# A change to a kernel

A Trainium2 kernel in raw Bass for eight cores. Each change is traced through the code before it is run; then its result is given, and at the end why.

## The inputs

From the reference program:

~~~python
D_MODEL = 1024
BATCH = 8
SEQ = 4096
DEPTH = 1
DA_HEADS = 4
DA_HEAD_DIM = 64
DA_V_DIM = 2 * DA_HEAD_DIM
DA_WIDTH = DA_HEADS * DA_V_DIM
QK_WIDTH = DA_HEADS * 2 * DA_HEAD_DIM
FT_GROUPS = 4
FT_GROUP_DIM = 128
FT_WIDTH = FT_GROUPS * FT_GROUP_DIM
MIX_WIDTH = DA_WIDTH + FT_WIDTH
IN_PROJ_WIDTH = 2 * QK_WIDTH + DA_WIDTH + FT_WIDTH
D_FF = 2816
CONV_WIDTH = 3
Q_BLOCK = 128
EPS = 1e-6
SUBLN_EPS = 1e-5
def setup_inputs(seed: int = 0) -> dict:
    key = jax.random.key(seed)
    ks = jax.random.split(key, 16)
    f32 = jnp.float32
    nrm = lambda k, shape, s: (jax.random.normal(k, shape, f32) * s)
    return {
        "x": jax.random.normal(ks[0], (BATCH, SEQ, D_MODEL), f32),
        "g_mix": 1.0 + nrm(ks[1], (DEPTH, D_MODEL), 0.02),
        "w_in": nrm(ks[2], (DEPTH, D_MODEL, IN_PROJ_WIDTH), D_MODEL ** -0.5),
        "lambda_q1": nrm(ks[3], (DEPTH, DA_HEAD_DIM), 0.1),
        "lambda_k1": nrm(ks[4], (DEPTH, DA_HEAD_DIM), 0.1),
        "lambda_q2": nrm(ks[5], (DEPTH, DA_HEAD_DIM), 0.1),
        "lambda_k2": nrm(ks[6], (DEPTH, DA_HEAD_DIM), 0.1),
        "g_subln": 1.0 + nrm(ks[7], (DEPTH, DA_V_DIM), 0.02),
        "w_ft": nrm(ks[8], (DEPTH, FT_GROUPS, FT_GROUP_DIM, FT_GROUP_DIM), FT_GROUP_DIM ** -0.5),
        "w_out": nrm(ks[9], (DEPTH, MIX_WIDTH, D_MODEL), MIX_WIDTH ** -0.5),
        "g_ffn": 1.0 + nrm(ks[10], (DEPTH, D_MODEL), 0.02),
        "w_up": nrm(ks[11], (DEPTH, D_MODEL, 2 * D_FF), D_MODEL ** -0.5),
        "w_conv": nrm(ks[12], (DEPTH, CONV_WIDTH, 2 * D_FF), CONV_WIDTH ** -0.5),
        "b_conv": nrm(ks[13], (DEPTH, 2 * D_FF), 0.01),
        "w_down": nrm(ks[14], (DEPTH, D_FF, D_MODEL), D_FF ** -0.5),
        "g_final": 1.0 + nrm(ks[15], (D_MODEL,), 0.02),
    }
~~~

## The kernel

This version passes the check below. Parts that the changes do not touch are left out, as marked.

~~~python
import math
from contextlib import ExitStack
import numpy as np
import concourse.bass as bass
import concourse.mybir as mybir
from concourse.bass_utils import run_bass_kernel_spmd
F32 = mybir.dt.float32
BF16 = mybir.dt.bfloat16
F16 = mybir.dt.float16
I32 = mybir.dt.int32
AF = mybir.ActivationFunctionType
ALU = mybir.AluOpType
AX = mybir.AxisListType
S_LEN = 4096
D = 1024
NT = S_LEN // 128
KC = D // 128
NH = 4
DFF = 2816
NCH = DFF // 128
EPS = 1e-6
SUBLN_EPS = 1e-5
LAMBDA_INIT = 0.8 - 0.6 * math.exp(0.0)
SLOPES = [2.0 ** (-8.0 * (h + 1) / NH) for h in range(NH)]
PI_IN = 3.1415925
FT_NORM = 1.0 / math.sqrt(4096.0 * 128.0)
def build_program():
    nc = bass.Bass("TRN2", target_bir_lowering=False, dynamic_dma_scratch_size=8192)
    def dr(n, shp, dt=F32, kind="ExternalInput"):
        return nc.dram_tensor(n, shp, dt, kind=kind).ap()
# ... lines 31 to 44 left out
    wup_s = nc.dram_tensor("wup_s", [NCH, 128, 2 * KC * 128], BF16).ap()
    wdn_s = nc.dram_tensor("wdn_s", [DFF, D], BF16).ap()
    wout_s = nc.dram_tensor("wout_s", [D, D], BF16).ap()
    y_s = nc.dram_tensor("y_s", [64, 128, 512], BF16).ap()
    SB0 = (nc.sbuf_base + 31) // 32 * 32
    MIX_O, CON_O, QT_O, KT_O, R_O = 0, 65536, 67584, 100352, 133120
    def at(name, shape, dt, off):
        return nc.alloc_sbuf_tensor_at(name, shape, dt, offset=SB0 + off)
    with ExitStack() as st:
        def sem(name):
            return st.enter_context(nc.semaphore(name))
        mixT = at("mixT", [128, 8, S_LEN], BF16, MIX_O)
        ident = at("ident", [128, 128], BF16, CON_O)
        gsub = at("gsub", [128, 128], F32, CON_O + 256)
        wcv = at("wcv", [128, 4, 2 * NCH], F32, CON_O + 768)
        lams = at("lams", [128, 8], F32, CON_O + 1472)
        nbias = at("nbias", [128, 1], F32, CON_O + 1504)
        ssF = at("ssF", [128, 8], F32, CON_O + 1536)
        ssE = at("ssE", [128, 4], F32, CON_O + 1568)
        ssq = at("ssqA", [128, 4], F32, CON_O + 1600)
        rden = at("rden", [128, 8], F32, CON_O + 1632)
        ssb = at("ssb", [128, 4], F32, CON_O + 1664)
        R2f = at("R2f", [128, 4], F32, CON_O + 1696)
        fpm = at("fpm", [128, NH, 2, 4], F32, CON_O + 1728)
        T2 = at("T2", [128, 64], BF16, CON_O + 1856)
        R2 = at("R2", [128, 4], I32, CON_O + 1984)
        win_sb = mixT[:, 0:4, :].rearrange("p a (b n) -> p (a b) n", n=2048)
        QT = at("QT", [128, NH, S_LEN], BF16, QT_O)
        KT = at("KT", [128, NH, S_LEN], BF16, KT_O)
        VA = at("VA", [128, NT, NH, 129], BF16, R_O)
        colb = at("colb", [128, NH, 60], F32, R_O + 33024)
        Bt = at("Bt", [128, NH, 2, 256], F16, R_O + 33984)
        ident16 = at("ident16", [128, 128], F16, R_O + 38080)
        G = at("G", [128, 4, 256], BF16, R_O + 38336)
        Qp = at("Qp", [128, 2, 2, 512], BF16, R_O + 73152)
        X_O, H_O, E_O = R_O + 40384, R_O + 56768, R_O + 77248
        NX = 3
        xt = [at("xt%d" % i, [128, D], F32, X_O + 4096 * i) for i in range(NX)]
        gmix = at("gmix", [128, D], F32, X_O + 12288)
        hT = [at("hT%d" % i, [128, KC, 512], BF16, H_O + 8192 * i) for i in range(2)]
        xn = [at("xn%d" % i, [128, D], BF16, E_O + 2048 * i) for i in range(2)]
        Di = at("Di", [128, 2, 256], I32, E_O + 4096)
        lamt = at("lamt", [128, 4, 64], F32, E_O + 6144)
        row_i = at("row_i", [128, 64], I32, E_O + 7168)
        row = at("row", [128, 64], F32, E_O + 7424)
# ... lines 90 to 101 left out
        WC = at("WC", [128, 256], F32, QT_O + 2 * 8192 + 7168)
# ... lines 103 to 105 left out
        PH = [at("PH%d" % i, [128, 8, 128], I32, X_O + 4096 * i) for i in range(4)]
        MB = at("MB", [128, 64, 128], BF16, H_O)
# ... lines 108 to 116 left out
        xn2 = [at("xn2_%d" % i, [128, D], BF16, QT_O + 28672 + 2048 * i) for i in range(2)]
        x1 = at("x1", [128, NX1, D], F32, KT_O)
        gffn = at("gffn", [128, D], F32, KT_O + 28672)
        Wdn = at("Wdn", [128, NCH, D], BF16, R_O)
        aT = at("aT", [128, NCH, 512], BF16, R_O + 45056)
        tgv = [at("tgv%d" % i, [128, 2, 2, 256], F32, R_O + 67584 + 4096 * i) for i in range(3)]
        gfin = at("gfin", [128, D], F32, R_O + 79872)
        junkF = at("junkF", [128, D], BF16, R_O + 83968)
        pt = st.enter_context(nc.psum_tensor("pt", [128, 1024], BF16))
        pa = st.enter_context(nc.psum_tensor("pa", [128, 1024], F32))
        pb = st.enter_context(nc.psum_tensor("pb", [128, 1024], F32))
        pc = st.enter_context(nc.psum_tensor("pc", [128, 1536], F32))
        N_CONST = 5 * 16
        SC128 = 2.0 * PI_IN / 128.0
        SC64 = 2.0 * PI_IN / 64.0
        SC4096 = 2.0 * PI_IN / 4096.0
        s_wupc, s_wdnc, s_woutc, s_wcv = sem("w_upcast"), sem("w_dncast"), sem("w_outcast"), sem("w_conv")
        s_wd, s_wo, s_gffn, s_gfin = sem("w_dn"), sem("w_out"), sem("w_gffn"), sem("w_gfin")
        s_proj, s_evA, s_evD, s_vev, s_xnA = sem("a_proj"), sem("a_evA"), sem("a_evD"), sem("a_vev"), sem("a_xn")
        s_phs, s_ph, s_MB, s_G = sem("d_phs"), sem("d_ph"), sem("d_MB"), sem("d_G")
        s_qz, s_qp, s_qk, s_exp = sem("b_qz"), sem("b_qp"), sem("b_qk"), sem("b_exp")
        s_ptf, s_pte = sem("b_ptf"), sem("b_pte")
        s_yst = [sem("d_yst%d" % i) for i in range(2)]
        s_y2 = [sem("d_y2_%d" % i) for i in range(3)]
        def evicted(n):
            sp, oi = divmod(n, 12)
            if on_scalar(oi):
                return s_evA, 4 * sp + oi // 2 + 1
            return s_evD, 8 * sp + (oi // 2 + 1 if oi < 8 else oi - 8 + 5)
        def on_scalar(oi):
            return oi < 8 and oi % 2 == 0
        NSP = NT // 4
        s_iota0, s_iotaB, s_iotaF, s_const, s_lam, s_lame = sem("a_iota"), sem("a_iotaB"), sem("a_iotaF"), sem("a_const"), sem("a_lam"), sem("a_lame")
        s_pre, s_prep, s_sin, s_wfs, s_gm2 = sem("a_pre"), sem("a_prep"), sem("a_sin"), sem("a_wfs"), sem("a_gm2")
        def phases(e, c):
            if c == 0:
                e.wait_ge(s_xnA, NT)
            if c >= 4:
                e.wait_ge(s_MB, c - 3)
            for i in range(8):
                e.scalar_tensor_tensor(out=PH[c % 4][:, i, :], in0=kp[:], scalar=row[:, 8 * c + i:8 * c + i + 1], in1=offt[:], op0=ALU.mult, op1=ALU.add).then_inc(s_phs, 1)
            e.wait_ge(s_phs, 8 * (c + 1))
            e.tensor_single_scalar(out=PH[c % 4][:], in_=PH[c % 4][:], scalar=4095, op=ALU.bitwise_and).then_inc(s_ph, 1)
        def sines(e, c):
            e.wait_ge(s_ph, c + 1)
            e.activation(out=MB[:, 8 * c:8 * c + 8, :], in_=PH[c % 4][:], func=AF.Sin, scale=SC4096, bias=nbias[:, 0:1]).then_inc(s_MB, 1)
        def projection():
            s_x = [sem("a_x%d" % i) for i in range(NX)]
            s_win = [sem("a_win%d" % i) for i in range(4)]
            s_gm = sem("a_gm")
            s_ident = sem("a_ident")
            s_sq, s_var, s_ln, s_rstd = sem("a_sq"), sem("a_var"), sem("a_ln"), sem("a_rstd")
            s_tr, s_hT, s_v = sem("a_tr"), sem("a_hT"), sem("a_v")
            def a_sync(e):
                def load_x(t):
                    if t >= NX:
                        e.wait_ge(s_xnA, t - NX + 1)
                    e.dma_start(out=xt[t % NX][:], in_=x_d[t * 128:(t + 1) * 128, :]).then_inc(s_x[t % NX], 16)
# ... lines 175 to 219 left out
            def a_tensor(e):
                e.wait_ge(s_ident, 1)
                for sp in range(NSP + 1):
                    for tt in range(4):
                        t = sp * 4 + tt
                        if sp < NSP:
# ... lines 226 to 228 left out
                            for kc in range(KC):
                                ins = e.transpose(pt[:, kc * 128:(kc + 1) * 128], xn[t % 2][:, kc * 128:(kc + 1) * 128], ident[:])
                            ins.then_inc(s_tr, 1)
                        if sp > 0:
# ... lines 233 to 265 left out
            def a_scalar(e):
                def statistics(t):
                    c = t % 4
                    e.wait_ge(s_x[t % NX], 16 * (t // NX + 1))
                    if t >= 4:
                        e.wait_ge(s_xnA, t - 3)
                    if t >= 2:
                        e.wait_ge(s_tr, t - 1)
                    e.activation(out=xn[t % 2][:], in_=xt[t % NX][:], func=AF.Square, accum_out=ssq[:, c:c + 1]).then_inc(s_sq, 1)
                    e.wait_ge(s_var, t + 1)
                    e.activation(out=ssq[:, c:c + 1], in_=ssq[:, c:c + 1], func=AF.Ln).then_inc(s_ln, 1)
                    e.wait_ge(s_ln, t + 1)
                    e.activation(out=ssq[:, c:c + 1], in_=ssq[:, c:c + 1], func=AF.Exp, scale=-0.5).then_inc(s_rstd, 1)
                statistics(0)
                for sp in range(NSP + 1):
                    for tt in range(4):
# ... lines 282 to 284 left out
                        if t == 20:
                            e.wait_ge(s_lam, 4)
                            e.activation(out=lams[:, 2:4], in_=lams[:, 0:2], func=AF.Exp).then_inc(s_lame, 1)
                        if t == 26:
                            e.wait_ge(s_prep, 18)
                            for half in range(2):
                                e.activation(out=WC[:, half * 128:(half + 1) * 128], in_=ci2[:, half, :], func=AF.Sin, scale=SC128, bias=nbias[:, 0:1]).then_inc(s_sin, 1)
                            e.activation(out=T2[:], in_=t2_i[:], func=AF.Sin, scale=SC64, bias=nbias[:, 0:1]).then_inc(s_sin, 1)
                        if t == 21:
                            e.wait_ge(s_pre, 1)
                            for h in range(NH):
                                for q in range(2):
                                    e.activation(out=fpm[:, h, q, :], in_=R2f[:], func=AF.Exp, scale=SLOPES[h] * (1 if q == 0 else -1))
                        if sp < NSP:
                            e.wait_ge(s_tr, t + 1)
                            if tt == 0 and sp >= 2:
                                e.wait_ge(s_proj, 12 * (sp - 1))
                            e.activation(out=hT[sp % 2][:, :, tt * 128:(tt + 1) * 128], in_=pt[:].rearrange("p (k n) -> p k n", k=KC), func=AF.Copy).then_inc(s_hT, 1)
                        if sp > 0:
                            for oi in range(tt * 3, tt * 3 + 3):
                                n = (sp - 1) * 12 + oi
                                if on_scalar(oi):
                                    e.wait_ge(s_proj, n + 1)
                                    dst = (QT, KT)[oi // 4]
                                    e.activation(out=dst[:, oi % 4, (sp - 1) * 512:sp * 512], in_=pc[:, n % 3 * 512:(n % 3 + 1) * 512], func=AF.Copy).then_inc(s_evA, 1)
                                    if sp == NSP:
                                        sines(e, oi // 2)
            def a_vector(e):
                def scaled(t):
                    c = t % 4
                    e.wait_ge(s_sq, t + 1)
                    e.tensor_scalar(out=ssq[:, c:c + 1], in0=ssq[:, c:c + 1], scalar1=1.0 / D, scalar2=EPS, op0=ALU.mult, op1=ALU.add).then_inc(s_var, 1)
                    e.wait_ge(s_rstd, t + 1)
                    if t >= 2:
                        e.wait_ge(s_tr, t - 1)
                    e.scalar_tensor_tensor(out=xn[t % 2][:], in0=xt[t % NX][:], scalar=ssq[:, c:c + 1], in1=gmix[:], op0=ALU.mult, op1=ALU.mult).then_inc(s_xnA, 1)
                def constants(part):
                    if part == 0:
# ... lines 323 to 359 left out
                        e.tensor_scalar(out=offc[:, 2:3], in0=ricol[:], scalar1=-16.0, scalar2=48.0, op0=ALU.mult, op1=ALU.add).then_inc(s_prep, 1)
                    elif part == 15:
                        e.wait_ge(s_prep, 13)
                        e.tensor_single_scalar(out=ci2[:, 0, :], in_=ci2[:, 0, :], scalar=127, op=ALU.bitwise_and).then_inc(s_prep, 1)
                        e.tensor_scalar(out=offt[:, 0:64], in0=kp[:, 0:64], scalar1=0.0, scalar2=offc[:, 0:1], op0=ALU.mult, op1=ALU.add).then_inc(s_prep, 1)
                        e.tensor_scalar(out=offt[:, 64:128], in0=kp[:, 64:128], scalar1=0.0, scalar2=offc[:, 1:2], op0=ALU.mult, op1=ALU.add).then_inc(s_prep, 1)
                        e.tensor_scalar(out=t2_i[:], in0=t2_i[:], scalar1=p64[:, 0:1], scalar2=offc[:, 2:3], op0=ALU.mult, op1=ALU.add).then_inc(s_prep, 1)
                    elif part == 17:
                        e.wait_ge(s_prep, 17)
                        e.tensor_single_scalar(out=t2_i[:], in_=t2_i[:], scalar=63, op=ALU.bitwise_and).then_inc(s_prep, 1)
                    elif part == 22:
                        e.wait_ge(s_gm2, 1)
                        for i, pg in enumerate((pa, pb)):
                            e.tensor_scalar(out=G[:, 2 * i:2 * i + 2, :].rearrange("p g n -> p (g n)"), in0=pg[:, 512:1024], scalar1=FT_NORM, scalar2=None, op0=ALU.mult).then_inc(s_G, 1)
                    elif part == 16:
                        e.wait_ge(s_lame, 1)
                        e.scalar_tensor_tensor(out=lams[:, 4:5], in0=lams[:, 3:4], scalar=-LAMBDA_INIT, in1=lams[:, 2:3], op0=ALU.add, op1=ALU.subtract)
                e.memset(nbias[:], -PI_IN)
                e.wait_ge(s_iota0, 1)
                e.tensor_single_scalar(out=ident[:], in_=iota_i[:], scalar=0, op=ALU.is_equal).then_inc(s_ident, 1)
                e.wait_ge(s_gm, 16)
                scaled(0)
                for sp in range(NSP + 1):
                    for tt in range(4):
                        t = sp * 4 + tt
                        if t + 1 < NT:
                            scaled(t + 1)
                        constants(4 * sp + tt - 8)
                        if sp > 0:
                            for oi in range(tt * 3, tt * 3 + 3):
                                n = (sp - 1) * 12 + oi
                                if not on_scalar(oi):
                                    e.wait_ge(s_proj, n + 1)
                                    src = pc[:, n % 3 * 512:(n % 3 + 1) * 512]
                                    cols = slice((sp - 1) * 512, sp * 512)
                                    dst = QT[:, oi % 4, cols] if oi < 4 else KT[:, oi % 4, cols] if oi < 8 else mixT[:, 4 + oi % 4, cols]
                                    e.tensor_copy(out=dst, in_=src).then_inc(s_evD, 1)
# ... lines 397 to 405 left out
        def attention():
            s_av, s_avb, s_oev = sem("b_av"), sem("b_avb"), sem("b_oev")
            s_num, s_nrm, s_ot, s_ss, s_var, s_ln, s_rstd, s_on = (sem("b_" + n) for n in ("num", "nrm", "ot", "ss", "var", "ln", "rstd", "on"))
            ptf = pt[:].bitcast(F32)
            blocks = [(h, r) for h in range(NH) for r in range(8)]
            steps = [(n, h, r, kt) for n, (h, r) in enumerate(blocks) for kt in range(NT)]
            F0 = 24
            def group_of(n, r, kt):
                return 2 * n + (1 if kt >= 4 * r + 2 else 0)
            def closes(r, kt):
                return kt == 4 * r + 1 or kt == NT - 1
            def slot_places(r):
                opening = 4 * r + 2
                return sorted([0, opening] + [k for k in (7, 11, 15, 19, 23) if abs(k - opening) >= 3][:4])
            def unit_at(n, r, kt):
                places = slot_places(r)
                if n < 1 or kt not in places:
                    return None
                if n < F0:
                    u = 6 * (n - 1) + places.index(kt)
                    return None if u >= 128 else ("z" if u % 2 == 0 else "y", u // 2)
                m = 6 * (n - F0) + places.index(kt)
                return None if m >= 32 else ("f", m)
            TURN = 28
            uses = []
            for n, h, r, kt in steps:
                if unit_at(n, r, kt):
                    uses.append(unit_at(n, r, kt))
                if n >= 1 and kt == TURN:
                    uses.append(("turn", n - 1))
            uses.append(("turn", len(blocks) - 1))
            use_no = {u: i for i, u in enumerate(uses)}
            def combine_places(r):
                return {0: (4, 8, 12, 16), 1: (2, 8, 12, 16), 2: (2, 4, 6, 12)}.get(r, (2, 4, 6, 9))
            def acc_ap(idx):
                o0 = (idx // 3) * 512 + (idx % 3) * 129
                return pc[:, o0:o0 + 129]
            def oul(t, idx):
                return Oul[:, t, idx // 3, (idx % 3) * 129:(idx % 3) * 129 + 129]
            def oul_rows(i0):
                return Oul[:, 0, :, :].rearrange("p b v -> p (b v)")[:, i0 * 129:(i0 + 4) * 129].rearrange("p (j v) -> p j v", j=4)[:, :, 0:128]
            def out_cols(m):
                q, g = divmod(m, 4)
                return mixT[:, 4 + g, :].rearrange("p (kb kq) -> p kb kq", kq=64)[:, :, q * 8:(q + 1) * 8]
            def b_sync(e):
                e.dma_start(out=wcv[:, 0:3, :], in_=wconv_d.rearrange("t (c p) -> p t c", p=128), allow_slow_non_contiguous=True).then_inc(s_wcv, 16)
                e.dma_start(out=wcv[:, 3, :], in_=bconv_d.rearrange("(c p) -> p c", p=128), allow_slow_non_contiguous=True).then_inc(s_wcv, 16)
                for b in range(64):
                    e.wait_ge(s_pte, use_no[("y", b)] + 1)
                    e.dma_start(out=y_s[b, :, :], in_=Yb[b % 2][:]).then_inc(s_yst[b % 2], 16)
                for i in range(2):
# ... lines 457 to 465 left out
            def b_pool(e):
                for n, (h, r) in enumerate(blocks):
                    if n >= 2:
                        e.wait_ge(s_qk, NT * (n - 1))
                        for c in range(2):
                            rows = slice(c * 64, c * 64 + 64)
                            e.tensor_copy(out=Qp[rows, n % 2, c, :], in_=QT[rows, h, r * 512:(r + 1) * 512]).then_inc(s_qp, 1)
            def turn(e, m):
                e.wait_ge(s_on, 4 * (m + 1))
                e.wait_ge(s_pte, use_no[("turn", m)])
                for j in range(4):
                    ins = e.transpose(pt[:, j * 128:(j + 1) * 128], on_t[:, j, :], ident[:])
                ins.then_inc(s_ptf, 1)
            def turn_last(e):
                turn(e, len(blocks) - 1)
            def b_tensor(e):
                def qk(si):
# ... lines 483 to 511 left out
                def unit(kind, i):
                    e.wait_ge(s_pte, use_no[(kind, i)])
                    if kind == "z":
                        for g in range(4):
# ... lines 516 to 533 left out
                for si, (n, h, r, kt) in enumerate(steps):
                    if si + 2 < len(steps):
                        qk(si + 2)
                    if unit_at(n, r, kt):
# ... lines 538 to 541 left out
            def b_scalar(e):
                def rstd(m):
                    e.wait_ge(s_var, m + 1)
                    e.activation(out=ssb[:], in_=ssb[:], func=AF.Ln).then_inc(s_ln, 1)
                    e.wait_ge(s_ln, m + 1)
                    e.activation(out=ssb[:], in_=ssb[:], func=AF.Exp, scale=-0.5).then_inc(s_rstd, 1)
                e.wait_ge(s_proj, 12 * NSP)
                for c in range(4, 8):
                    sines(e, c)
                for si, (n, h, r, kt) in enumerate(steps):
# ... lines 552 to 554 left out
                    if si >= 3:
                        e.wait_ge(s_av, si - 2)
                    e.activation(out=Eb[:, si % 3, :, :].rearrange("p c n -> p (c n)"), in_=ps[:, 0:1024], func=AF.Exp, bias=colb[:, h, a + 28:a + 29], scale=0.125).then_inc(s_exp, 1)
                    if kt == 22 and n >= 1:
                        rstd(n - 1)
                rstd(len(blocks) - 1)
            def combine_part(e, m, part):
                h, r = blocks[m]
# ... lines 563 to 576 left out
                else:
# ... lines 578 to 583 left out
                    e.wait_ge(s_ss, 4 * (m + 1))
                    e.tensor_scalar(out=ssb[:], in0=ssb[:], scalar1=1.0 / 128, scalar2=SUBLN_EPS, op0=ALU.mult, op1=ALU.add).then_inc(s_var, 1)
            def combine(e, m):
                for part in range(4):
                    combine_part(e, m, part)
            def scaled_rows(e, m):
                e.wait_ge(s_rstd, m + 1)
                if m >= 1:
                    e.wait_ge(s_ptf, use_no[("turn", m - 1)] + 1)
                for j in range(4):
                    e.scalar_tensor_tensor(out=on_t[:, j, :], in0=oul(0, j)[:, 0:128], scalar=ssb[:, j:j + 1], in1=gsub[:], op0=ALU.mult, op1=ALU.mult).then_inc(s_on, 1)
            def rows_out(e, m):
                h, r = blocks[m]
                e.wait_ge(s_ptf, use_no[("turn", m)] + 1)
                e.tensor_copy(out=mixT[:, h, r * 512:(r + 1) * 512], in_=pt[:, 0:512]).then_inc(s_pte, 1)
            def b_vector(e):
                def unit_out(kind, i):
                    e.wait_ge(s_ptf, use_no[(kind, i)] + 1)
                    if kind == "z":
                        e.tensor_copy(out=Zb[i % 2][:], in_=ptf).then_inc(s_pte, 1)
                    elif kind == "y":
                        if i >= 2:
                            e.wait_ge(s_yst[i % 2], 16 * (i // 2))
                        e.tensor_copy(out=Yb[i % 2][:], in_=ptf).then_inc(s_pte, 1)
                    else:
                        e.tensor_copy(out=out_cols(i), in_=ptf.rearrange("p (k n) -> p n k", k=8)).then_inc(s_pte, 1)
                phases(e, 7)
                e.wait_ge(s_MB, 8)
                for si, (n, h, r, kt) in enumerate(steps):
# ... lines 613 to 628 left out
                            e.tensor_copy(out=Oul[:, t, bk, 0:w_], in_=pc[:, bk * 512:bk * 512 + w_]).then_inc(s_oev, 1)
                    if unit_at(n, r, kt):
                        unit_out(*unit_at(n, r, kt))
                    if n >= 1:
                        for part, place in enumerate(combine_places(r)):
                            if kt == place:
                                combine_part(e, n - 1, part)
                        if kt == 26:
                            scaled_rows(e, n - 1)
                        if kt == TURN:
                            rows_out(e, n - 1)
            return (b_sync, b_pool, b_tensor, b_scalar, b_vector), (steps, blocks, uses, use_no, turn_last, combine, scaled_rows, rows_out)
        def mlp(steps, blocks, uses, use_no, turn_last, combine, scaled_rows, rows_out):
            NB = 8
            HU = 2 * NCH
            s_x = [sem("f_xin%d" % i) for i in range(NX1)]
            s_y = [sem("f_y%d" % i) for i in range(NX1)]
            s_wup = [sem("f_wup%d" % i) for i in range(3)]
            s_outp, s_x1, s_sq, s_var, s_ln, s_rstd, s_xn = (sem("f_" + n) for n in ("outp", "x1", "sq", "var", "ln", "rstd", "xn"))
            s_tr, s_h2T, s_edge = sem("f_tr"), sem("f_h2T"), sem("f_edge")
            s_up, s_ctr, s_cnv, s_silu, s_aT = sem("f_up"), sem("f_ctr"), sem("f_cnv"), sem("f_silu"), sem("f_aT")
            s_down, s_res, s_sqE, s_varE, s_lnE, s_rstdE, s_yn = (sem("f_" + n) for n in ("down", "res", "sqE", "varE", "lnE", "rstdE", "yn"))
            HEAD = 5
            up_buf = (pc, pa, pb)
            def fronts_of(b):
                return list(range(4 * b + HEAD, min(4 * b + HEAD + 4, NT)))
            def banks(q):
                return up_buf[q % 3][:, 0:1024].rearrange("p (h n) -> p h n", h=2)
            def f_sync(e):
                def load_wup(n):
                    if n >= 3:
                        e.wait_ge(s_up, 2 * (n - 2))
                    e.dma_start(out=wup[n % 3][:].rearrange("p a k c -> p (a k c)"), in_=wup_s[n % NCH, :, :]).then_inc(s_wup[n % 3], 16)
                def load_x(T):
                    if T >= NX1:
                        e.wait_ge(s_y[T % NX1], 16 * (T // NX1))
                    e.dma_start(out=x1[:, T % NX1, :], in_=x_d[T * 128:(T + 1) * 128, :]).then_inc(s_x[T % NX1], 16)
                def store_y(g):
                    e.wait_ge(s_yn, g + 1)
                    e.dma_start(out=y_d[g * 128:(g + 1) * 128, :], in_=x1[:, g % NX1, :]).then_inc(s_y[g % NX1], 16)
                e.wait_ge(s_qp, 2 * 16)
                e.wait_ge(s_woutc, 16)
                for c in range(4):
                    e.dma_start(out=Wout[:, 2 * c:2 * c + 2, :], in_=wout_s[c * 256:(c + 1) * 256, :].rearrange("(k p) n -> p k n", p=128)).then_inc(s_wo, 16)
                e.wait_ge(s_qp, 2 * 24)
                e.wait_ge(s_wupc, 16 * 2 * KC)
                load_wup(0)
                load_wup(1)
                e.wait_ge(s_ptf, use_no[("f", 31)] + 1)
                for T in range(HEAD):
                    load_x(T)
                e.wait_ge(s_qk, len(steps))
                e.dma_start(out=gffn[:], in_=gffn_d.partition_broadcast(128)).then_inc(s_gffn, 16)
                e.wait_ge(s_pte, len(uses))
                e.dma_start(out=gfin[:], in_=gfin_d.partition_broadcast(128)).then_inc(s_gfin, 16)
                for b in range(NB):
                    fr = fronts_of(b)
                    for T in fr[0:2]:
                        load_x(T)
                    for i in range(NCH):
                        n = b * NCH + i
                        if i == 0 and b >= 1:
                            continue
                        if n + 2 < NB * NCH:
                            load_wup(n + 2)
                    if b < NB - 1:
                        load_wup((b + 1) * NCH + 2)
                    for j in range(4):
                        store_y(4 * b + j)
                        if j + 2 < len(fr):
                            load_x(fr[j + 2])
                for slot in range(NX1):
                    e.wait_ge(s_y[slot], 16 * len(range(slot, NT, NX1)))
            def f_pool(e):
                e.wait_ge(s_wdnc, 32)
                e.wait_ge(s_pte, len(uses))
                for i in range(NCH):
                    e.dma_start(out=Wdn[:, i, :], in_=wdn_s[i * 128:(i + 1) * 128, :]).then_inc(s_wd, 16)
                for u in range(NB * NCH):
                    b, i = divmod(u, NCH)
                    if i == 0 and b >= 1:
                        e.wait_ge(s_down, 8 * b)
                    e.wait_ge(s_silu, u + 1)
                    e.wait_ge(s_cnv, 4 * (u + 1))
                    e.tensor_tensor(out=aT[:, i, :], in0=tgv[u % 3][:, 0, :, :].rearrange("p h n -> p (h n)"), in1=tgv[u % 3][:, 1, :, :].rearrange("p h n -> p (h n)"), op=ALU.mult).then_inc(s_aT, 1)
            def f_tensor(e):
                def out_proj(T):
                    pp = pa if T % 2 == 0 else pb
                    if T >= 2:
                        e.wait_ge(s_x1, T - 1)
                    for half in range(2):
                        for kc in range(KC):
                            ins = e.matmul(pp[:, half * 512:(half + 1) * 512], lhsT=mixT[:, kc, T * 128:(T + 1) * 128], rhs=Wout[:, kc, half * 512:(half + 1) * 512], start=(kc == 0), stop=(kc == KC - 1))
                    ins.then_inc(s_outp, 1)
                def turn(T):
                    e.wait_ge(s_xn, T + 1)
                    if T >= 1:
                        e.wait_ge(s_h2T, T)
                    else:
                        e.wait_ge(s_pte, len(uses))
                    for kc in range(KC):
                        ins = e.transpose(pt[:, kc * 128:(kc + 1) * 128], xn2[T % 2][:, kc * 128:(kc + 1) * 128], ident[:])
                    ins.then_inc(s_tr, 1)
                def up(b, i, gv):
# ... lines 733 to 736 left out
                    pp = banks(q)
                    ck = b * NCH + i
                    for half in range(2):
                        if i == 0 and gv == 0:
# ... lines 741 to 748 left out
                    ins.then_inc(s_up, 1)
                def down(g):
                    b, j = divmod(g, 4)
                    if g >= 1:
                        e.wait_ge(s_res, g)
                    for half in range(2):
                        for i in range(NCH):
                            if j == 0 and half == 0:
                                e.wait_ge(s_aT, b * NCH + i + 1)
                            ins = e.matmul(pc[:, half * 512:(half + 1) * 512], lhsT=aT[:, i, j * 128:(j + 1) * 128], rhs=Wdn[:, i, half * 512:(half + 1) * 512], start=(i == 0), stop=(i == NCH - 1))
                        ins.then_inc(s_down, 1)
                e.wait_ge(s_wo, 64)
                e.wait_ge(s_exp, len(steps))
                e.wait_ge(s_pte, len(uses) - 1)
                for T in range(HEAD):
                    out_proj(T)
                    if T == 1:
                        turn_last(e)
                    if T >= 2:
                        turn(T - 2)
                turn(HEAD - 2)
                turn(HEAD - 1)
                for b in range(NB):
                    e.wait_ge(s_x1, min(4 * b + HEAD, NT))
                    if b >= 1:
                        e.wait_ge(s_res, 4 * b)
                    e.wait_ge(s_edge, 3 if b < NB - 1 else 6)
                    for i in range(NCH):
                        e.wait_ge(s_wup[(b * NCH + i) % 3], 16 * ((b * NCH + i) // 3 + 1))
                        for gv in range(2):
                            up(b, i, gv)
                    fr = fronts_of(b)
                    if fr:
                        e.wait_ge(s_cnv, 2 * (HU * (b + 1) - 2))
                        out_proj(fr[0])
                    e.wait_ge(s_wd, 16 * NCH)
                    e.wait_ge(s_cnv, 2 * (HU * (b + 1) - 1))
                    for j in range(4):
                        down(4 * b + j)
                        if j == 0:
                            e.wait_ge(s_cnv, 2 * HU * (b + 1))
                        if j + 1 < len(fr):
                            out_proj(fr[j + 1])
                        if j < len(fr):
                            turn(fr[j])
            def f_scalar(e):
                def square(T):
                    e.wait_ge(s_x1, T + 1)
                    if T >= 2:
                        e.wait_ge(s_tr, T - 1)
                    c = T % 8
                    e.activation(out=xn2[T % 2][:], in_=x1[:, T % NX1, :], func=AF.Square, accum_out=ssF[:, c:c + 1]).then_inc(s_sq, 1)
                    e.wait_ge(s_var, T + 1)
                    e.activation(out=ssF[:, c:c + 1], in_=ssF[:, c:c + 1], func=AF.Ln).then_inc(s_ln, 1)
                    e.wait_ge(s_ln, T + 1)
                    e.activation(out=ssF[:, c:c + 1], in_=ssF[:, c:c + 1], func=AF.Exp, scale=-0.5).then_inc(s_rstd, 1)
                def transposed(T):
                    e.wait_ge(s_tr, T + 1)
                    e.activation(out=mixT[:, :, T * 128:(T + 1) * 128], in_=pt[:].rearrange("p (k m) -> p k m", k=KC), func=AF.Copy).then_inc(s_h2T, 1)
                def final_rstd(g):
                    j = g % 4
                    e.wait_ge(s_res, g + 1)
                    if g >= 4:
                        e.wait_ge(s_yn, g - 3)
                    e.activation(out=junkF[:], in_=x1[:, g % NX1, :], func=AF.Square, accum_out=ssE[:, j:j + 1]).then_inc(s_sqE, 1)
                    e.wait_ge(s_varE, g + 1)
                    e.activation(out=ssE[:, j:j + 1], in_=ssE[:, j:j + 1], func=AF.Ln).then_inc(s_lnE, 1)
                    e.wait_ge(s_lnE, g + 1)
                    e.activation(out=ssE[:, j:j + 1], in_=ssE[:, j:j + 1], func=AF.Exp, scale=-0.5).then_inc(s_rstdE, 1)
                def silu(u):
                    e.wait_ge(s_cnv, 4 * u + 2)
                    e.activation(out=tgv[u % 3][:, 0, :, :], in_=tgv[u % 3][:, 0, :, :], func=AF.Silu).then_inc(s_silu, 1)
                for T in range(HEAD):
                    square(T)
                    if T >= 1:
                        transposed(T - 1)
                transposed(HEAD - 1)
                e.wait_ge(s_wcv, 32)
                for b in range(NB):
                    for i in range(NCH):
                        u = b * NCH + i
                        if u >= 3:
                            e.wait_ge(s_aT, u - 2)
                        for gv in range(2):
                            ch = i + gv * NCH
                            e.wait_ge(s_up, 2 * u + gv + 1)
                            e.activation(out=tgv[u % 3][:, gv, :, :], in_=banks(2 * i + gv)[:, :, 1:257], func=AF.Identity, scale=wcv[:, 1, ch:ch + 1], bias=wcv[:, 3, ch:ch + 1]).then_inc(s_ctr, 1)
                        if i > 0:
                            silu(u - 1)
                    silu(NCH * (b + 1) - 1)
                    fr = fronts_of(b)
                    if fr:
                        square(fr[0])
                    for j in range(4):
                        final_rstd(4 * b + j)
                        if j < len(fr):
                            transposed(fr[j])
                        if j + 1 < len(fr):
                            square(fr[j + 1])
            def f_vector(e):
                def residual(T):
                    pp = pa if T % 2 == 0 else pb
                    xs = x1[:, T % NX1, :]
                    e.wait_ge(s_x[T % NX1], 16 * (T // NX1 + 1))
                    e.wait_ge(s_outp, T + 1)
                    e.tensor_tensor(out=xs, in0=xs, in1=pp[:], op=ALU.add).then_inc(s_x1, 1)
                def normed(T):
                    xs = x1[:, T % NX1, :]
                    c = T % 8
                    e.wait_ge(s_sq, T + 1)
                    e.tensor_scalar(out=ssF[:, c:c + 1], in0=ssF[:, c:c + 1], scalar1=1.0 / D, scalar2=EPS, op0=ALU.mult, op1=ALU.add).then_inc(s_var, 1)
                    e.wait_ge(s_rstd, T + 1)
                    e.scalar_tensor_tensor(out=xn2[T % 2][:], in0=xs, scalar=ssF[:, c:c + 1], in1=gffn[:], op0=ALU.mult, op1=ALU.mult).then_inc(s_xn, 1)
                combine(e, len(blocks) - 1)
                residual(0)
                scaled_rows(e, len(blocks) - 1)
                residual(1)
                rows_out(e, len(blocks) - 1)
                e.wait_ge(s_gffn, 16)
                e.wait_ge(s_wcv, 32)
                for T in range(2, HEAD + 2):
                    normed(T - 2)
                    if T < HEAD:
                        residual(T)
                    if T == HEAD - 1:
                        e.wait_ge(s_x1, HEAD)
                        for buf in up_buf:
                            e.memset(buf[:, 0:1], 0.0).then_inc(s_edge, 1)
                e.wait_ge(s_gfin, 16)
                for b in range(NB):
                    e.wait_ge(s_edge, 3 if b < NB - 1 else 6)
                    for i in range(NCH):
                        u = b * NCH + i
                        for gv in range(2):
                            n = 2 * u + gv
                            ch = i + gv * NCH
                            dst = tgv[u % 3][:, gv, :, :]
                            src = banks(2 * i + gv)
# ... lines 887 to 889 left out
                            e.scalar_tensor_tensor(out=dst, in0=src[:, :, 2:258], scalar=wcv[:, 2, ch:ch + 1], in1=dst, op0=ALU.mult, op1=ALU.add).then_inc(s_cnv, 1)
                    fr = fronts_of(b)
                    if fr:
                        residual(fr[0])
                        normed(fr[0])
                    for j in range(4):
                        g = 4 * b + j
                        xs = x1[:, g % NX1, :]
                        e.wait_ge(s_down, 2 * (g + 1))
                        e.tensor_tensor(out=xs, in0=xs, in1=pc[:, 0:1024], op=ALU.add).then_inc(s_res, 1)
                        if g == 4 * (NB - 1) - 1:
                            e.wait_ge(s_res, g + 1)
                            e.wait_ge(s_x1, NT)
                            for buf in up_buf:
                                e.memset(buf[:, 512 + 257:512 + 258], 0.0).then_inc(s_edge, 1)
                        e.wait_ge(s_sqE, g + 1)
                        e.tensor_scalar(out=ssE[:, j:j + 1], in0=ssE[:, j:j + 1], scalar1=1.0 / D, scalar2=EPS, op0=ALU.mult, op1=ALU.add).then_inc(s_varE, 1)
                        if j + 1 < len(fr):
                            residual(fr[j + 1])
                        e.wait_ge(s_rstdE, g + 1)
                        e.scalar_tensor_tensor(out=xs, in0=xs, scalar=ssE[:, j:j + 1], in1=gfin[:], op0=ALU.mult, op1=ALU.mult).then_inc(s_yn, 1)
                        if j + 1 < len(fr):
                            normed(fr[j + 1])
            return f_sync, f_pool, f_tensor, f_scalar, f_vector
        a_sync, a_pool, a_tensor, a_scalar, a_vector = projection()
        (b_sync, b_pool, b_tensor, b_scalar, b_vector), parts = attention()
        f_sync, f_pool, f_tensor, f_scalar, f_vector = mlp(*parts)
        def sync(e):
            a_sync(e)
            b_sync(e)
            f_sync(e)
        def pool(e):
            a_pool(e)
            b_pool(e)
            f_pool(e)
        def tensor(e):
            a_tensor(e)
            b_tensor(e)
            f_tensor(e)
        def scalar(e):
            a_scalar(e)
            b_scalar(e)
            f_scalar(e)
        def vector(e):
            a_vector(e)
            b_vector(e)
            f_vector(e)
# ... lines 937 to 943 left out
def kernel(**inputs):
    nc = build_program()
    x = np.asarray(inputs["x"], dtype=np.float32)
    B = x.shape[0]
# ... lines 948 to 958 left out
    res = run_bass_kernel_spmd(nc, in_maps, core_ids=list(range(B)))
    return np.stack([np.asarray(r["y"], dtype=np.float32) for r in res.results], axis=0)
~~~

## The check

Each version is built for the chip and then run in the instruction-level simulator with its race detector on. The run must end, and the outputs must be finite and agree with the reference within bounds. A version can fail by a data race, a semaphore race, a deadlock, NaN or inf, wrong values, a read of memory that it has not written, or a refusal by the build. The simulator fills memory that was never written with NaN and refuses most reads of bytes that still belong to an earlier tile. The race detector takes semaphore waits and drains, with what follows from them, as order. Queue order serves between TensorE's matmuls and transposes, except in the row-tile case below; on another engine it does not order a compute instruction's write after an earlier compute instruction's read, whatever the distance. It also counts as data races, when nothing orders them, two engines on one PSUM bank and 32-partition quadrant, reads included; two matmuls from different row tiles of one tiling mode into one bank and quadrant; and two Pool instructions in which different Q7 cores both read or both write the same 16 partitions, the cores being counted from each operand's start partition. A wait on an engine's compute instruction covers its earlier compute instructions. Most reads of SBUF or PSUM bytes last written under another tensor's name are refused, padding included.

## Change 1, to the kernel above

~~~diff
--- before.py
+++ after.py
@@ -679,7 +679,7 @@
                     load_x(T)
                 e.wait_ge(s_qk, len(steps))
                 e.dma_start(out=gffn[:], in_=gffn_d.partition_broadcast(128)).then_inc(s_gffn, 16)
-                e.wait_ge(s_pte, len(uses))
+                pass
                 e.dma_start(out=gfin[:], in_=gfin_d.partition_broadcast(128)).then_inc(s_gfin, 16)
                 for b in range(NB):
                     fr = fronts_of(b)
~~~

### Trace

1. The diff has one hunk, in `f_sync`. `e.wait_ge(s_pte, len(uses))` becomes `pass`. The next line is `e.dma_start(out=gfin[:], ...)` with `.then_inc(s_gfin, 16)`. Touched: the start time of the write to `gfin`, hence bytes R_O+79872 to R_O+83968. No shape, count or increment changes.

2. Waits that precede the `gfin` DMA on the sync queue now: `s_qp` 48, `s_wupc`, `s_ptf` at `use_no[("f", 31)] + 1`, and `s_qk` at `len(steps)`. The last is 32 blocks × 32 key tiles = 1024. The `gffn` DMA in between is only issued; it is not awaited. So the `gfin` write may begin once all 1024 score matmul steps are complete.

3. Question: is `s_qk` = 1024 late enough to mean attention is finished? The printed loop in `b_tensor` runs `if si + 2 < len(steps): qk(si + 2)`, so scores run two steps ahead. `qk(1023)` is issued at the head of trip si = 1021. At that point the exp of steps 1022 and 1023 and the value products of steps 1021 to 1023 are still to come. The exp of step 1023 needs the scores of step 1023, so it comes after the 1024th increment of `s_qk` in any schedule. The removed wait stood much later. The last entry of `uses` is `("turn", 31)`, its `s_pte` increment is in `rows_out`, and that follows `scaled_rows`, which follows `combine`, which reads accumulators built by all products.

4. Which bytes are live in that window? `Eb` is written by `e.activation(out=Eb[:, si % 3, :, :]..., func=AF.Exp, ...)` with 1024 columns a slot. Its declaration is left out (lines 90 to 101 or 103 to 105), so its place is derived from the room available. Three slots of 2×512 elements take 6144 bytes if 2 bytes wide.

5. Space available during attention, in bytes. `mixT`, 0 to 65536, holds heads' outputs and the FT columns. Constants run to CON_O+2000 of 2048. `QT` and `KT` are in use by the last heads, and `QT` space is being refilled with `Wout` and `wup`. From R_O: `VA` 33024, `colb`, `Bt`, `ident16`, `G` end at 40384. X_O, 40384 to 56768, is 16384 bytes. `MB` holds 56768 to 73152, `Qp` 73152 to 77248. E_O = R_O+77248 is free once `xn`, `Di`, `lamt` and `row` of the projection are dead.

6. X_O and E_O must supply `Oul`, `Zb`, `Yb` and `on_t`. If `Oul` has two group slots of three banks of 387 fp32, it takes 9288; `Zb` and `Yb`, two each of 512 bf16, take 4096; `on_t` takes 1024. That is 14408; in X_O it would leave 1976, too little for 6144. `Eb` therefore appears to stand at E_O, as that offset's name also suggests: R_O+77248 to R_O+83392. The exact declaration is unseen, so this is inference from sizes. If `Oul` stood there instead, its last `combine` reads would be just as late.

7. Overlap: slot 0 is 77248 to 79296, slot 1 is 79296 to 81344, slot 2 is 81344 to 83392. `gfin`, 79872 to 83968, covers most of slot 1 and all of slot 2. Last trips: 1021 % 3 = 1, 1022 % 3 = 2, 1023 % 3 = 0. Step 1021's slot 1 is read by products issued after `qk(1023)`, and step 1022's slot 2 is read later still. Neither read is awaited by the sync queue.

8. Could another line order them? The `s_exp` wait at `len(steps)` sits in `f_tensor`, on another engine. `s_av` is waited on by Scalar, not by sync. The Pool wait on `s_pte` at `len(uses)` guards only the `Wdn` loads. `load_x` for T < 5 has no wait. Nothing closes it.

9. The other moved effects: `load_x` in block 0 and `load_wup(2)` now also issue earlier. `load_x(5)`, `load_x(6)` write `x1` slots over `KT`, which `s_qk` 1024 protects if those slots are below `gffn`. `load_wup` 2 writes `wup` space in `QT`, whose last `Qp` copy is also before the last scores. `e.wait_ge(s_gfin, 16)` still precedes Vector's use, and `s_gfin` has one producer, so no semaphore race appears.

10. Weighing: the unordered `gfin` write against the last reads of `Eb` is present on every schedule as a missing order. Corrupted last rows would be a consequence met later. The forecast is a data race on SBUF; the remaining doubt is the undisplayed place of `Eb`.

Verdict before the run: it fails with a data race (chance of passing: 5 in 100).

### Result

The version failed with a data race.

~~~text
RaceCondition: Single-core race (core 0)
WRITE(gfin_123) without proper synchronization with prior op READ(Eb_105) which is PE instruction #12719, but this WRITE is only synchronized with PE instructions through #12716. The current op is SDMA packets on HWDGE queue of SP (qSPDynamicHW) engines 0,1,2,3,4,5,6,7,8,9,10,11,12,13,14,15 (#134 on engine 0).
Prior Instruction I-17015 :  PE Matmult out=[dt.float32@pc_set+258:[[1536, 128], [1, 129]]] in=[dt.bfloat16@VA_60_set+15351:[[16512, 128], [1, 129]], dt.bfloat16@Eb_105_set+1280:[[3072, 128], [1, 128]]] start_tensor_calc=False stop_tensor_calc=True tile_size=(128, 128) tile_position=(0, 0)  update:S[b_avb]++1
Current Instruction I-371 :  SP DMACopy out=[dt.float32@gfin_123_set:[[1024, 128], [1, 1024]]] in=[dt.float32@g_final_set:[[0, 128], [1, 1024]]] queue=qSPDynamicHW mode=Copy oob_is_err=True cce_op=AluOpType.bypass single_packet=False ant_dge_precooked=True  update:S[w_gfin]+=16
~~~

## Why change 1 failed

Another version passed the same check. Against the failing version (the hunks that bear on the fault; 8 others are left out):

~~~diff
--- before.py
+++ after.py
@@ -679,7 +682,7 @@
                     load_x(T)
                 e.wait_ge(s_qk, len(steps))
                 e.dma_start(out=gffn[:], in_=gffn_d.partition_broadcast(128)).then_inc(s_gffn, 16)
-                pass
+                e.wait_ge(s_pte, len(uses))
                 e.dma_start(out=gfin[:], in_=gfin_d.partition_broadcast(128)).then_inc(s_gfin, 16)
                 for b in range(NB):
                     fr = fronts_of(b)
~~~

The deleted `e.wait_ge(s_pte, len(uses))` was what held the `gfin` load until attention had finished. Without it, SP's latest wait is `s_qk` at 1024. `qk(si + 2)` runs ahead, so `qk(1023)` is issued in trip 1021, before that trip's value products.

The message names such a product. `VA_60_set+15351` is 119 × 129, so kt 29, head 3: block 31, step 1021, slot 1021 % 3 = 1. Its `Eb_105_set+1280` lies 256 elements into slot 1.

`Eb`'s declaration is left out. With base R_O+77248 the read covers R_O+79808 to R_O+80064, and `gfin` starts at R_O+79872. Reads at +1024 and +1152 would end by R_O+79808. That fits PE #12716 as the last score matmul and #12719 as the third product (likely).

The rule comes from the check: a write that no wait or drain, nor what follows from them, orders after another engine's read of the same bytes is a data race.

The printed hunk puts the wait back. The last `s_pte` count comes from `rows_out` for block 31, behind `turn_last`, itself behind the `combine` that needs every product. This cures the fault.

A chip has the same hazard, since the Trainium skill's architecture page calls unsynced concurrent access to the same memory a real hazard. `gfin` bytes could enter the last products. Whether the timing would hit is not run.

The trace in hindsight. The forecast was right. Steps 3, 7 and 8 decided it.

Step 3 overclaims "the exp of steps 1022 and 1023 ... are still to come": exp 1022's printed wait is `s_av` at 1020, so it may run before `qk(1023)` completes; only 1023 must follow. Step 8's "guards only the Wdn loads" is false: that wait precedes Pool's `aT` writes too. Step 2's list omits `s_woutc` 16 and the earlier `s_pte` waits of `b_sync`, none of which covers the last products. Step 4 places the left-out declaration of `Eb` in lines 90 to 105 only, but lines 108 to 116 are left out too.

Steps 4 to 7 guessed `Eb`'s place. The result settles bf16 and 3072 elements a row (6144 bytes), and agrees with base E_O. Step 6's sizes for `Oul`, `Zb`, `Yb` and `on_t`, step 8's `load_x` without a wait and step 9's `wup` place rest on left-out lines.

To carry over. When a wait before a DMA into reused SBUF is removed, find the last reader of the old bytes and check that a remaining wait covers it; a count of score matmuls that run two steps ahead does not cover the products that follow.
